# Routing tail and start of the dense expert phase on the vector engine: the first two U splits and the `dense_begun` signal are issued inside `routing`, and the shift by four becomes a two-tensor operation

A Trainium2 kernel in raw Bass, reviewed for correctness before it was run.

## The reference

~~~python
import jax, jax.numpy as jnp
from jax import lax
import numpy as np
D_MODEL = 1024
BATCH = 1
SEQ = 128
DEPTH = 2
DEC_BATCH = 1
DEC_SEQ = 512
PAST_LEN = 128
GRID_W = 64
N_MIXERS = 2
N_ATTN_LAYERS = (DEPTH + N_MIXERS - 1) // N_MIXERS
N_POOL_LAYERS = DEPTH // N_MIXERS
N_HEADS = 8
N_KV_HEADS = 2
HEAD_DIM = 128
GROUP = N_HEADS // N_KV_HEADS
QKV_DIM = (N_HEADS + 2 * N_KV_HEADS) * HEAD_DIM
ROPE_AXIS_DIM = HEAD_DIM // 2
ROPE_THETA = 10000.0
Q_BLOCK = 128
POOL_WINDOWS = (2, 4, 8, 16)
N_POOL_GROUPS = 4
POOL_GROUP_DIM = D_MODEL // N_POOL_GROUPS
PEER_HEADS = 8
PEER_N_KEYS = 128
PEER_N_EXPERTS = PEER_N_KEYS * PEER_N_KEYS
PEER_TOPK = 16
PEER_QUERY_DIM = 256
PEER_HALF = PEER_QUERY_DIM // 2
PEER_BLOCK = 128
EPS = 1e-6
kernel_name = "hybrid_dit_gqa_pool_peer_step"
def rmsnorm(x, g):
    xf = x.astype(jnp.float32)
    y = xf * lax.rsqrt(jnp.mean(xf * xf, axis=-1, keepdims=True) + EPS)
    return y.astype(x.dtype) * g
def adaln(cond, w, b):
    m = jax.nn.silu(cond) @ w + b
    return jnp.split(m, 6, axis=-1)
def modulate(x, g, shift, scale):
    return rmsnorm(x, g) * (1.0 + scale) + shift
def grid_rope_tables(n):
    rows = n // GRID_W
    row = jnp.repeat(jnp.arange(rows), GRID_W).astype(jnp.float32)
    col = jnp.tile(jnp.arange(GRID_W), rows).astype(jnp.float32)
    half = ROPE_AXIS_DIM // 2
    inv = jnp.power(ROPE_THETA, -jnp.arange(half, dtype=jnp.float32) / half)
    ar = row[:, None] * inv[None, :]
    ac = col[:, None] * inv[None, :]
    return (jnp.cos(ar), jnp.sin(ar), jnp.cos(ac), jnp.sin(ac))
def rotate(x, cos, sin):
    half = x.shape[-1] // 2
    cos = cos[:, None, :].astype(x.dtype)
    sin = sin[:, None, :].astype(x.dtype)
    x1, x2 = x[..., :half], x[..., half:]
    return jnp.concatenate([x1 * cos - x2 * sin, x1 * sin + x2 * cos], axis=-1)
def apply_rope2d(x, tables):
    cr, sr, cc, sc = tables
    return jnp.concatenate([rotate(x[..., :ROPE_AXIS_DIM], cr, sr),
                            rotate(x[..., ROPE_AXIS_DIM:], cc, sc)], axis=-1)
def qkv_proj(h, w_qkv, q_g, k_g):
    b, s, _ = h.shape
    qkv = h @ w_qkv
    nq = N_HEADS * HEAD_DIM
    nk = N_KV_HEADS * HEAD_DIM
    q = qkv[..., :nq].reshape(b, s, N_HEADS, HEAD_DIM)
    k = qkv[..., nq:nq + nk].reshape(b, s, N_KV_HEADS, HEAD_DIM)
    v = qkv[..., nq + nk:].reshape(b, s, N_KV_HEADS, HEAD_DIM)
    return rmsnorm(q, q_g), rmsnorm(k, k_g), v
def block_attention(q, k, v):
    b, s = q.shape[:2]
    nb = s // Q_BLOCK
    qb = q.reshape(b, nb, Q_BLOCK, N_KV_HEADS, GROUP, HEAD_DIM).transpose(1, 0, 2, 3, 4, 5)
    scale = HEAD_DIM ** -0.5
    def one(qi):
        sc = jnp.einsum('bqkgd,btkd->bkgqt', qi, k).astype(jnp.float32) * scale
        p = jax.nn.softmax(sc, axis=-1).astype(v.dtype)
        return jnp.einsum('bkgqt,btkd->bqkgd', p, v)
    o = lax.map(one, qb)
    return o.transpose(1, 0, 2, 3, 4, 5).reshape(b, s, N_HEADS * HEAD_DIM)
def pool_mixer(h, w, scale):
    b, s, _ = h.shape
    hf = h.astype(jnp.float32)
    t = jnp.arange(s)
    outs = []
    for j, win in enumerate(POOL_WINDOWS):
        xg = hf[..., j * POOL_GROUP_DIM:(j + 1) * POOL_GROUP_DIM]
        cs = jnp.concatenate([jnp.zeros((b, 1, POOL_GROUP_DIM), jnp.float32), jnp.cumsum(xg, axis=1)], axis=1)
        lo = jnp.clip(t - win // 2, 0, s)
        hi = jnp.clip(t + win // 2, 0, s)
        mean = (cs[:, hi] - cs[:, lo]) / (hi - lo).astype(jnp.float32)[None, :, None]
        outs.append((mean - xg).astype(h.dtype) @ w[j])
    return jnp.concatenate(outs, axis=-1) * scale
def peer(h, wq, keys, u, v):
    b, s, d = h.shape
    x = h.reshape(-1, d)
    t = x.shape[0]
    q = (x @ wq).reshape(t, PEER_HEADS, 2, PEER_HALF)
    sc = jnp.einsum('thpc,hpnc->thpn', q, keys).astype(jnp.float32)
    s_top, i_top = lax.top_k(sc, PEER_TOPK)
    cand = (s_top[:, :, 0, :, None] + s_top[:, :, 1, None, :]).reshape(t, PEER_HEADS, PEER_TOPK * PEER_TOPK)
    cs, ci = lax.top_k(cand, PEER_TOPK)
    i1 = jnp.take_along_axis(i_top[:, :, 0], ci // PEER_TOPK, axis=-1)
    i2 = jnp.take_along_axis(i_top[:, :, 1], ci % PEER_TOPK, axis=-1)
    idx = i1 * PEER_N_KEYS + i2
    g = jax.nn.softmax(cs, axis=-1).astype(h.dtype)
    nb = t // PEER_BLOCK
    xb = x.reshape(nb, PEER_BLOCK, d)
    ib = idx.reshape(nb, PEER_BLOCK, PEER_HEADS, PEER_TOPK)
    gb = g.reshape(nb, PEER_BLOCK, PEER_HEADS, PEER_TOPK)
    def one(args):
        xi, ii, gi = args
        a = jnp.einsum('thkd,td->thk', u[ii], xi)
        act = jax.nn.gelu(a, approximate=False) * gi
        return jnp.einsum('thk,thkd->td', act, v[ii])
    out = lax.map(one, (xb, ib, gb))
    return out.reshape(b, s, d)
def setup_inputs(seed: int = 0) -> dict:
    key = jax.random.key(seed)
    ks = jax.random.split(key, 24)
    f32 = jnp.float32
    nrm = lambda k, shp: jax.random.normal(k, shp, f32)
    return {
        "x_prompt": nrm(ks[0], (BATCH, SEQ, D_MODEL)),
        "x_sample": nrm(ks[1], (DEC_BATCH, DEC_SEQ, D_MODEL)),
        "cache_k": nrm(ks[2], (DEC_BATCH, N_ATTN_LAYERS, PAST_LEN, N_KV_HEADS, HEAD_DIM)),
        "cache_v": nrm(ks[3], (DEC_BATCH, N_ATTN_LAYERS, PAST_LEN, N_KV_HEADS, HEAD_DIM)),
        "c": nrm(ks[4], (DEC_BATCH, D_MODEL)),
        "c_ctx": nrm(ks[5], (D_MODEL,)),
        "ada_w": nrm(ks[6], (DEPTH, D_MODEL, 6 * D_MODEL)) * (0.5 * D_MODEL ** -0.5),
        "ada_b": nrm(ks[7], (DEPTH, 6 * D_MODEL)) * 0.02,
        "norm_mix_g": 1.0 + 0.1 * nrm(ks[8], (DEPTH, D_MODEL)),
        "norm_ffn_g": 1.0 + 0.1 * nrm(ks[9], (DEPTH, D_MODEL)),
        "final_norm_g": 1.0 + 0.1 * nrm(ks[10], (D_MODEL,)),
        "attn_w_qkv": nrm(ks[11], (N_ATTN_LAYERS, D_MODEL, QKV_DIM)) * D_MODEL ** -0.5,
        "attn_q_norm_g": 1.0 + 0.1 * nrm(ks[12], (N_ATTN_LAYERS, HEAD_DIM)),
        "attn_k_norm_g": 1.0 + 0.1 * nrm(ks[13], (N_ATTN_LAYERS, HEAD_DIM)),
        "attn_w_o": nrm(ks[14], (N_ATTN_LAYERS, N_HEADS * HEAD_DIM, D_MODEL)) * (N_HEADS * HEAD_DIM) ** -0.5,
        "pool_w": nrm(ks[15], (N_POOL_LAYERS, N_POOL_GROUPS, POOL_GROUP_DIM, POOL_GROUP_DIM)) * POOL_GROUP_DIM ** -0.5,
        "pool_scale": 1.0 + 0.1 * nrm(ks[16], (N_POOL_LAYERS, D_MODEL)),
        "peer_wq": nrm(ks[17], (DEPTH, D_MODEL, PEER_HEADS * PEER_QUERY_DIM)) * D_MODEL ** -0.5,
        "peer_keys": nrm(ks[18], (DEPTH, PEER_HEADS, 2, PEER_N_KEYS, PEER_HALF)) * PEER_HALF ** -0.5,
        "peer_u": nrm(ks[19], (DEPTH, PEER_N_EXPERTS, D_MODEL)) * D_MODEL ** -0.5,
        "peer_v": nrm(ks[20], (DEPTH, PEER_N_EXPERTS, D_MODEL)),
    }
def reference(x_prompt, x_sample, cache_k, cache_v, c, c_ctx, ada_w, ada_b, norm_mix_g, norm_ffn_g,
              final_norm_g, attn_w_qkv, attn_q_norm_g, attn_k_norm_g, attn_w_o, pool_w, pool_scale,
              peer_wq, peer_keys, peer_u, peer_v):
    x = x_prompt
    new_k_list = []
    new_v_list = []
    for i in range(DEPTH):
        sh1, sc1, g1, sh2, sc2, g2 = adaln(c_ctx, ada_w[i], ada_b[i])
        h = modulate(x, norm_mix_g[i], sh1, sc1)
        j = i // N_MIXERS
        if i % N_MIXERS == 0:
            q, k, v = qkv_proj(h, attn_w_qkv[j], attn_q_norm_g[j], attn_k_norm_g[j])
            new_k_list.append(k)
            new_v_list.append(v)
            mix = block_attention(q, k, v) @ attn_w_o[j]
        else:
            mix = pool_mixer(h, pool_w[j], pool_scale[j])
        x = x + g1 * mix
        h = modulate(x, norm_ffn_g[i], sh2, sc2)
        x = x + g2 * peer(h, peer_wq[i], peer_keys[i], peer_u[i], peer_v[i])
    y_prompt = rmsnorm(x, final_norm_g)
    new_k = jnp.stack(new_k_list, axis=1)
    new_v = jnp.stack(new_v_list, axis=1)
    x = x_sample
    tables = grid_rope_tables(x_sample.shape[1])
    for i in range(DEPTH):
        sh1, sc1, g1, sh2, sc2, g2 = [m[:, None, :] for m in adaln(c, ada_w[i], ada_b[i])]
        h = modulate(x, norm_mix_g[i], sh1, sc1)
        j = i // N_MIXERS
        if i % N_MIXERS == 0:
            q, k, v = qkv_proj(h, attn_w_qkv[j], attn_q_norm_g[j], attn_k_norm_g[j])
            q = apply_rope2d(q, tables)
            k = apply_rope2d(k, tables)
            k_all = jnp.concatenate([cache_k[:, j], k], axis=1)
            v_all = jnp.concatenate([cache_v[:, j], v], axis=1)
            mix = block_attention(q, k_all, v_all) @ attn_w_o[j]
        else:
            mix = pool_mixer(h, pool_w[j], pool_scale[j])
        x = x + g1 * mix
        h = modulate(x, norm_ffn_g[i], sh2, sc2)
        x = x + g2 * peer(h, peer_wq[i], peer_keys[i], peer_u[i], peer_v[i])
    y_sample = rmsnorm(x, final_norm_g)
    return (y_prompt, y_sample, new_k, new_v)
_drawn_inputs = setup_inputs
def setup_inputs(seed=0):
    import zlib
    import numpy as np
    out = dict(_drawn_inputs(seed))
    spreads = {}
    factors = {'attn_q_norm_g': 2.679}
    for name, (base, spread) in spreads.items():
        noise = np.random.default_rng([zlib.crc32(name.encode()), seed]).standard_normal(out[name].shape)
        drawn = base * np.exp(spread * noise) if base else spread * noise
        out[name] = __import__('jax').numpy.asarray(drawn.astype(out[name].dtype))
    for name, factor in factors.items():
        out[name] = (out[name] * factor).astype(out[name].dtype)
    return out
~~~

## The kernel before

This version passed the check below.

Parts that the change does not touch are left out, as marked.

~~~python
from contextlib import ExitStack
import numpy as np
import concourse.bass as bass
from concourse import mybir
ALU = mybir.AluOpType
ACT = mybir.ActivationFunctionType
AX = mybir.AxisListType
F32 = mybir.dt.float32
U32 = mybir.dt.uint32
P = 128
D = 1024
K = D // P
DEPTH = 2
TS, TP = 512, 128
T = TS + TP
TILES = T // P
SEGS = ((0, TS), (TS, T))
NH, NKV, HD = 8, 2, 128
KT = (P + TS) // P
SCALE = HD ** -0.5
EPS = 1e-6
WINDOWS = (2, 4, 8, 16)
PH, NKEY, TOPK = 8, 128, 16
HP = 2 * PH
BLOCKS = ((0, 1, 16), (1, 2, 8), (3, 4, 4), (7, 9, 2))
CANDS = sum(n * w for _, n, w in BLOCKS)
NCAND = CANDS - 1
NE = NKEY * NKEY
CH = 512
NADA = 6 * D // CH
NMIX = 2 * D // CH
PAD = 8
PW = PAD + TS + 2 * PAD + TP + PAD
PSEG = ((PAD, PAD + TS), (3 * PAD + TS, 3 * PAD + T))
LOWEST = -3.0e38
GT = 2
DT = TILES - GT
TD = DT * P
NG = GT * P
RING = 8
GROUP = 8
GROUPS = NKEY // GROUP
ITERS = GROUPS // 2
ROWS = NG // ITERS
PER = ROWS // GROUP
PAIRS = NKEY // 2
XCUT = 4
XK = K // XCUT
TB = 64
HOT = 4
SLOTS = 4
HALF = PH // 2
TH = T // 2
QG = NH // 2
UNITS = 2 * TILES
CHUNKS = 4 * TILES
SCR = 3
F32R = mybir.dt.float32r
O_C = 0
O_B = O_C + 2 * K
O_G = O_B + DEPTH * 6 * K
O_H = O_G + 5 * K
O_PS = O_H + 2
N_SMALL = O_PS + K
C_ID, C_ONE, C_ROT, C_IO, C_SEL = 0, P, 2 * P, 3 * P, 4 * P
C_TH = C_SEL + 2
C_RT = C_TH + TOPK
N_RT = sum(w - 1 for w in WINDOWS)
N_CONST = C_RT + N_RT
CG = 4
CW = P // CG
ADA_FIRST = [(0, j) for j in range(NMIX)]
ADA_MID = [(0, j) for j in range(NMIX, 5 * D // CH)]
ADA_LATER = ([(0, j) for j in range(5 * D // CH, NADA)] + [(1, j) for j in range(3 * D // CH)],
             [(1, j) for j in range(5 * D // CH, NADA)])
EARLY = [("ada",) + a for a in ADA_FIRST[2:]]
ADA_POOL = [(1, j) for j in range(3 * D // CH, 5 * D // CH)]
# ... lines 78 to 147 left out
def build(nc, ins, outs):
    xT_d, small_d, const_d, trig_d, ck_d, cv_d, ada_d, qkv_d, wo_d, pw_d, wq_d, keys_d, u_d, v_d, uT_d, vP_d = ins
    y_d, nk_d, nv_d = outs
    ORDER = order_of_units()
    A, Dn, Tn, Mn, Nn = {}, {}, {}, {}, {}
    BEFORE, R, R_END = {}, {}, {}
# ... lines 154 to 167 left out
    STORES, LAST_LOAD, SHARED = {}, {}, {}
# ... lines 169 to 188 left out
    CN = {c[0]: n for n, c in enumerate(chunks)}
    for unit, first_use in SHARED.items():
        CN[unit] = CN[first_use]
    with ExitStack() as ctx:
        def sb(name, shape, dt=F32, where=None):
            return (where or ctx).enter_context(nc.sbuf_tensor(name, shape, dt))
        def sem(name):
            return ctx.enter_context(nc.semaphore(name))
        bankA = [ctx.enter_context(nc.psum_tensor(f"bankA{i}", [P, 1024], F32)) for i in range(2)]
        bankD = [ctx.enter_context(nc.psum_tensor(f"bankD{i}", [P, 1024], F32)) for i in range(2)]
        gates_d = nc.dram_tensor("gates_scratch", [TD // TB, P, NKEY, TB], F32).ap()
# ... lines 200 to 214 left out
        a8 = sb("a8", [P, ROWS])
        idxc = sb("idxc", [P, 2, RING], U32)
        ident = const[:, C_ID:C_ID + P]
        ones = const[:, C_ONE:C_ONE + P]
# ... lines 219 to 222 left out
        with ExitStack() as front:
            std = sb("std", [P, T], where=front)
            keys = sb("keys", [P, HP, NKEY], where=front)
            adar = sb("adar", [P, 2, CH], where=front)
            wch = sb("wch", [P, 2, K * CH], where=front)
# ... lines 228 to 247 left out
            QT, OT = qT[:, 0:NH, :], qT[:, NH:2 * NH, :]
# ... lines 249 to 252 left out
                pair = flat[:, b * 2 * D:(b + 1) * 2 * D]
                return pair[:, 0:D], pair[:, D:2 * D]
            pw_split = [split_pair(olo.rearrange("p h t -> p (h t)"), b) for b in range(2)]
            vw_split = [split_pair(ohi.rearrange("p h t -> p (h t)")[:, D:NH * T], b) for b in range(2)]
            ow_split = [split_pair(headr, b) for b in range(2)]
            PT = sq[:, :, :].rearrange("p k t -> p (k t)").rearrange("p (b j q) -> p b j q", b=2, j=KT)
            with ExitStack() as rt:
                gbuf = sb("gbuf", [P, 2, NKEY, TB], where=rt)
                hot = sb("hot", [P, SLOTS, 2, HOT, P], where=rt)
                mask = sb("mask", [P, 2, HALF, TOPK, TOPK], where=rt)
                sc = sb("sc", [P, SCR, 4, NKEY], where=rt)
                sc2 = sb("sc2", [P, 8, NKEY], where=rt)
                cand = sb("cand", [P, HALF, CANDS], where=rt)
                cand2 = sb("cand2", [P, HALF, CANDS], where=rt)
                top = sb("top", [P, 2, HALF, TOPK], where=rt)
                topi = sb("topi", [P, 2, HALF, TOPK], U32, where=rt)
                topf = sb("topf", [P, 2, HALF, TOPK], where=rt)
                csv = sb("csv", [P, HALF, TOPK], where=rt)
                csi = sb("csi", [P, HALF, TOPK], U32, where=rt)
                pick = sb("pick", [P, 3, HALF * TOPK], U32, where=rt)
                low4 = sb("low4", [P, 1], U32, where=rt)
                i12 = sb("i12", [P, 2, 2, PH * TOPK], where=rt)
                gt = sb("gt", [P, 2, PH * TOPK], where=rt)
                pickT = sb("pickT", [P, 3, P], where=rt)
                qtok = sb("qtok", [P, CH], where=rt)
                qTt = sb("qTt", [P, CH], where=rt)
            with ExitStack() as pl:
                pads = sb("pads", [P, K, PW], where=pl)
                win2 = sb("win2", [P, 2, 2, PW], where=pl)
                adap = sb("adap", [P, len(ADA_POOL) - 1, K * CH], where=pl)
            with ExitStack() as dn:
                uraw = sb("uraw", [P, 2, 2 * D], where=dn)
                vraw = sb("vraw", [P, 2, 2 * D], where=dn)
                hh = sb("hh", [P, K, TD], F32R, where=dn)
                hl = sb("hl", [P, K, TD], F32R, where=dn)
                htok = sb("htok", [P, GT, D], where=dn)
                uh = sb("uh", [P, 2, D], F32R, where=dn)
                ul = sb("ul", [P, 2, D], F32R, where=dn)
                vh = sb("vh", [P, 2, D], F32R, where=dn)
                vl = sb("vl", [P, 2, D], F32R, where=dn)
                wt = sb("wt", [P, 2, TD], where=dn)
                wh = sb("wh", [P, 2, TD], F32R, where=dn)
                wl = sb("wl", [P, 2, TD], F32R, where=dn)
# ... lines 296 to 310 left out
        gpeak = bankD[0][:, 512 + P + PH:512 + P + PH + HALF]
        ytok = uraw[:, :, :].rearrange("p s d -> p (s d)")[:, 0:DT * D].rearrange("p (t d) -> p t d", d=D)
        abank = [bankA[0][:, 512 * i:512 * i + TD] for i in range(2)]
        ybank = [bankA[1], bankD[0], bankD[1]]
# ... lines 315 to 406 left out
        NSPLIT = NH + NKV + 2
        QFIRST = NKV + 2
# ... lines 409 to 433 left out
        def _(sp):
# ... lines 435 to 444 left out
            def store_gates(L, t):
                for half in range(2):
                    n = (L * DT + t) * 2 + half
                    sp.wait_ge(g_out, (n + 1) * (TB // HOT) + 2)
                    sp.dma_start(gates_d[2 * t + half], gbuf[:, half, :, :]).then_inc(stored[half], 16)
            def load_u(L, p, slot):
# ... lines 451 to 459 left out
            def expert_loads(L):
                def group(g, last=False):
                    for p in range(GROUP // 2):
                        q = g * GROUP + (2 * p + L * NKEY)
                        if not (last and p >= 2):
                            sp.wait_ge(ul_ready, q + (2 + 2))
                            load_u(L, g * (GROUP // 2) + (p + 2), p % 2)
                            sp.wait_ge(vl_ready, q + (2 + 2))
                            load_v(L, g * (GROUP // 2) + (p + 2), p % 2)
                        if p % 2 and not last:
                            sp.wait_ge(wm_ready, q + (2 + 4))
                            load_gates(g * GROUP + (2 * p + 6), p // 2)
                sp.wait_ge(stored[0], 16 * ((L + 1) * DT + 1))
                for p in range(2):
                    load_u(L, p, p)
                for p in range(2):
                    load_v(L, p, p)
                sp.wait_ge(stored[1], 16 * ((L + 1) * DT + 1))
                sp.wait_ge(r_full, R_END[L])
                load_gates(0, 0)
# ... lines 480 to 486 left out
            for n, (name, last) in enumerate(chunks):
# ... lines 488 to 520 left out
                if n in LAST_LOAD:
                    L = LAST_LOAD[n]
# ... lines 523 to 531 left out
        def _(pool):
            pool.sem_inc(hotg_ready, 1)
            for u in range(QFIRST):
                pool.wait_ge(whi_ready, u + 1)
                hi, lo = split_parts(u)
                pool.tensor_tensor(lo, split_source(u), hi.bitcast(F32), ALU.subtract).then_inc(wlo_first, 1)
            for L in range(DEPTH):
                if L == 1:
# ... lines 540 to 565 left out
                def scale_hot(t):
                    pool.wait_ge(pickT_ready, t + 1 + L * DT)
                    with pool.Fori(0, P // HOT // SLOTS) as k:
                        for b in range(SLOTS):
                            pool.wait_ge(hot_ready, (t + L * DT) * (P // HOT) + k * SLOTS + (b + 1))
                            pool.sem_inc(pool_passed, 1)
                            t0 = k * SLOTS * HOT + b * HOT
# ... lines 573 to 610 left out
        def _(act):
# ... lines 612 to 615 left out
            def turn_and_score(u):
                L = u // CHUNKS
# ... lines 618 to 621 left out
                act.wait_ge(sc_full, u + 1)
                act.copy(sc[:, u % SCR, :, :], scored[L].rearrange("p (c n) -> p c n", n=NKEY)).then_inc(sc_copied, 1)
            def exponent(L, t):
                act.wait_ge(gexp_in, L * TILES + t + 1)
                act.activation(gt[:, t % 2, :], gt[:, t % 2, :], ACT.Exp).then_inc(gexp_out, 1)
            def keep_gates(L, t):
                for half in range(2):
                    n0 = ((L * DT + t) * 2 + half) * (TB // HOT)
                    act.wait_ge(stored[half], 16 * (L * DT + t + 1))
                    with act.Fori(0, TB // HOT // 2) as k:
                        for b in range(2):
                            act.wait_ge(g_full, k * 2 + (n0 + b + 1 + SLOTS))
                            act.copy(gbuf[:, half, :, bass.ds(k * 2 * HOT + b * HOT, HOT)],
                                     bankD[1][:, b * 512:(b + 1) * 512].rearrange("p (t i) -> p i t", i=NKEY)
                                     ).then_inc(g_out, 1)
            def route(L):
                waiting = None
                for name in route_order(L):
                    kind = name[0]
                    if kind == "wq":
                        if waiting is not None:
                            turn_and_score(waiting)
                            if waiting == L * CHUNKS + 6:
# ... lines 645 to 656 left out
                    elif kind == "adat":
# ... lines 658 to 660 left out
                        act.copy(mod[:, name[1], j // 2, 4 * (j % 2):4 * (j % 2) + 4, :],
                                 ring[L][n % 2][:, 0:8].rearrange("p (m c) -> p m c", c=2)).then_inc(r_free, 1)
                    if waiting is not None:
                        turn_and_score(waiting)
                        waiting = None
                    if kind == "gates":
                        exponent(L, name[2] + 1)
                        keep_gates(L, name[2])
                    elif kind == "htok":
                        act.wait_ge(stored[1], 16 * ((L + 1) * DT + 1))
                        act.copy(hh[:, :, :], hT[:, :, 0:TD]).then_inc(split_h, 1)
                        for j in range(GT):
# ... lines 673 to 675 left out
            def experts(L):
                def split_u(q, b, c, n):
                    act.wait_ge(a_done, q + 1)
                    act.sem_inc(act_passed, 1)
                    act.wait_ge(uraw_ready[b], n * 16 + 16)
                    act.copy(uh[:, c, :], uraw[:, b, c * D:(c + 1) * D]).then_inc(uh_ready, 1)
                def group(g, last=False):
                    for c in range(GROUP):
# ... lines 684 to 699 left out
                for c in range(2):
                    split_u(L * NKEY + c, 0, c, L * (PAIRS // 2))
                act.wait_ge(dense_begun, L + 1)
                with act.Fori(0, ITERS) as g:
                    group(g)
# ... lines 705 to 708 left out
                group(GROUPS - 1, last=True)
                act.wait_ge(v_done, (L + 1) * NKEY + 2)
                act.copy(ytok[:, 0, :], ybank[0][:, :]).then_inc(yt_act, 1)
                act.copy(ytok[:, 2, :], ybank[2][:, :]).then_inc(yt_act, 1)
# ... lines 713 to 830 left out
        def _(v):
            steps = [0]
            def then(ins):
                steps[0] += 1
                ins.then_inc(step, 1)
                v.wait_ge(step, steps[0])
            def mark(ins):
                steps[0] += 1
                ins.then_inc(step, 1)
# ... lines 840 to 888 left out
            def weight_rest(u):
                v.wait_ge(whi_ready, u + 1)
                hi, lo = split_parts(u)
                v.tensor_tensor(lo, split_source(u), hi.bitcast(F32), ALU.subtract).then_inc(wlo_ready, 1)
            def head_rest(h):
                v.wait_ge(ohi_ready, h + 1)
                v.tensor_tensor(olo[:, h, :], OT[:, h, :], ohi[:, h, :].bitcast(F32), ALU.subtract).then_inc(olo_ready, 1)
            def update(name, m, gate_of, segs=SEGS, halves=False):
                n = Dn[name]
# ... lines 898 to 988 left out
            def pooling():
                v.wait_ge(pads_zeroed, 1)
                edge = C_RT
                for j, win in enumerate(WINDOWS):
# ... lines 993 to 1001 left out
                        s, d, cur = 2 * s, 1 - d, win2[:, d, :, :]
                    for a, b in PSEG:
                        sides = [(a - half, half, edge)]
                        if half > 1:
                            sides.append((b - win + 1, half - 1, edge + half))
                        for p0, n, c in sides:
                            last = v.tensor_tensor(cur[:, :, p0:p0 + n], cur[:, :, p0:p0 + n],
                                                   const[:, c:c + n].unsqueeze(1).to_broadcast([P, 2, n]), ALU.mult)
                    then(last)
                    edge += win - 1
                    for c, (a, b) in enumerate(SEGS):
                        q0, q1 = PSEG[c]
                        last = v.scalar_tensor_tensor(out=sq[:, 2 * j:2 * j + 2, a:b], in0=cur[:, :, q0 - half:q1 - half],
                                                      scalar=1.0 / win, in1=centre[:, :, q0:q1],
                                                      op0=ALU.mult, op1=ALU.subtract)
                    last.then_inc(pooled_ready, 1)
                    if j:
                        for m in (2 * j - 2, 2 * j - 1):
                            update(("pool", m), m, (1, 2))
                for m in (K - 2, K - 1):
                    update(("pool", m), m, (1, 2))
            def routing(L):
                by_tile = lambda x: x[:, :].rearrange("p (s t) -> p t s", t=GT)
                heads = lambda x: x.rearrange("p (h k) -> p h k", k=TOPK)
                def search(t, p):
                    hf = half_at(t, p)
                    u0 = (L * TILES + t) * 4 + 2 * p
                    s = L * UNITS + 2 * t + p
                    found = [0] * 8
                    for some in ((0,), (1,)) if t == 0 and p == 0 else ((0, 1),):
                        sets = [(4 * j + i, j, i, i % 2, 2 * half_at(t, j) + i // 2) for j in some for i in range(4)]
                        seen, left = {}, {}
                        for n, j, i, c, h in sets:
                            if i == 0:
                                v.wait_ge(sc_copied, u0 + j + 1)
                            seen[n] = mark(v.max(top[:, c, h, 0:8], sc[:, (u0 + j) % SCR, i, :]))
                        for n, j, i, c, h in sets:
                            v.wait_ge(step, seen[n])
                            v.max_index(topi[:, c, h, 0:8], top[:, c, h, 0:8], sc[:, (u0 + j) % SCR, i, :])
                        for n, j, i, c, h in sets:
                            last = v.match_replace(out=sc2[:, n, :], in_to_replace=top[:, c, h, 0:8],
                                                   in_values=sc[:, (u0 + j) % SCR, i, :], imm_value=LOWEST)
                            if i == 3:
                                last.then_inc(sc_used, 1)
                            else:
                                left[n] = mark(last)
                        for n, j, i, c, h in sets:
                            if i == 3:
                                v.wait_ge(sc_used, u0 + j + 1)
                            else:
                                v.wait_ge(step, left[n])
                            seen[n] = mark(v.max(top[:, c, h, 8:16], sc2[:, n, :]))
                        for n, j, i, c, h in sets:
                            v.wait_ge(step, seen[n])
                            found[n] = mark(v.max_index(topi[:, c, h, 8:16], top[:, c, h, 8:16], sc2[:, n, :]))
                    if t == TILES - 1 and p == 0:
                        row_numbers(t - 1)
                    o = 0
                    for i0, ni, w in BLOCKS:
                        last = v.tensor_tensor(cand[:, :, o:o + ni * w].rearrange("p t (a b) -> p t a b", b=w),
                                               top[:, 0, :, i0:i0 + ni].unsqueeze(3).to_broadcast([P, HALF, ni, w]),
                                               top[:, 1, :, 0:w].unsqueeze(2).to_broadcast([P, HALF, ni, w]), ALU.add)
                        o += ni * w
                    summed = mark(last)
                    if s:
                        v.wait_ge(mask_scaled, s)
                    v.wait_ge(step, found[7])
                    v.tensor_copy(topf[:, 1, :, :], topi[:, 1, :, :])
                    v.wait_ge(step, summed)
                    most = [mark(v.max(csv[:, h, 0:8], cand[:, h, 0:NCAND])) for h in range(HALF)]
                    for h in range(HALF):
                        v.wait_ge(step, most[h])
                        v.max_index(csi[:, h, 0:8], csv[:, h, 0:8], cand[:, h, 0:NCAND])
                    peaks = mark(v.tensor_copy(gpeak, csv[:, :, 0]))
                    rest = [mark(v.match_replace(out=cand2[:, h, 0:NCAND], in_to_replace=csv[:, h, 0:8],
                                                 in_values=cand[:, h, 0:NCAND], imm_value=LOWEST)) for h in range(HALF)]
                    for h in range(HALF):
                        v.wait_ge(step, rest[h])
                        most[h] = mark(v.max(csv[:, h, 8:16], cand2[:, h, 0:NCAND]))
                    for h in range(HALF):
                        v.wait_ge(step, most[h])
                        last = v.max_index(csi[:, h, 8:16], csv[:, h, 8:16], cand2[:, h, 0:NCAND])
                    chosen = mark(last)
                    ci = csi[:, :, :].rearrange("p t k -> p (t k)")
                    n = HALF * TOPK
                    v.wait_ge(step, peaks)
                    last = v.tensor_tensor(heads(gt[:, t % 2, hf * n:(hf + 1) * n]), csv[:, :, :],
                                           gpeak.unsqueeze(2).to_broadcast([P, HALF, TOPK]), ALU.subtract)
                    if p:
                        last.then_inc(gexp_in, 1)
                    before = t - 1 if t and not p else None
                    if before is not None:
                        v.wait_ge(gexp_out, L * TILES + t)
                        added = mark(v.tensor_reduce(gsum, heads(gt[:, before % 2, :]), AX.X, ALU.add))
                    v.wait_ge(step, chosen)
                    block = mark(v.tensor_scalar(pick[:, 0, :], ci, 4, None, ALU.logical_shift_right))
                    if before is not None:
                        v.wait_ge(step, added)
                        turned_over = mark(v.reciprocal(gsum, gsum))
                    if s:
                        v.wait_ge(mask_done, s)
                    v.tensor_tensor(mask[:, 0, :, :, :].rearrange("p t k a -> p (t k) a"),
                                    ci.unsqueeze(2).to_broadcast([P, n, TOPK]),
                                    first_of.unsqueeze(1).to_broadcast([P, n, TOPK]), ALU.is_ge)
                    v.wait_ge(step, block)
                    width = mark(v.tensor_tensor(pick[:, 1, :], low4[:, :].to_broadcast([P, n]), pick[:, 0, :],
                                                 ALU.logical_shift_right))
                    if before is not None:
                        v.wait_ge(step, turned_over)
                        share(before)
                    base = topf[:, 0, :, 0:1]
                    if L and t >= DT:
                        v.tensor_scalar(base, topi[:, 0, :, 0:1], float(L * NKEY), None, ALU.add)
                    else:
                        v.tensor_copy(base, topi[:, 0, :, 0:1])
                    v.wait_ge(step, width)
                    within = mark(v.tensor_tensor(pick[:, 2, :], ci, pick[:, 1, :], ALU.bitwise_and))
                    v.tensor_tensor(topf[:, 0, :, 1:TOPK], topi[:, 0, :, 1:TOPK], topi[:, 0, :, 0:TOPK - 1], ALU.subtract)
                    v.wait_ge(step, within)
                    v.tensor_tensor(mask[:, 1, :, :, :].rearrange("p t k a -> p (t k) a"),
                                    pick[:, 2, :].unsqueeze(2).to_broadcast([P, n, TOPK]),
                                    iota[:, 0:TOPK].unsqueeze(1).to_broadcast([P, n, TOPK]), ALU.is_equal
                                    ).then_inc(mask_ready, 1)
                def share(t):
                    g3 = heads(gt[:, t % 2, :])
                    out = g3 if t < DT else heads(by_tile(gate)[:, t - DT, :])
                    v.tensor_tensor(out, g3, gsum.unsqueeze(2).to_broadcast([P, PH, TOPK]), ALU.mult
                                    ).then_inc(routed, 1)
                def normalise(t):
# ... lines 1131 to 1134 left out
                def row_numbers(t):
                    i1, i2 = i12[:, t % 2, 0, :], i12[:, t % 2, 1, :]
                    v.wait_ge(mask_done, L * UNITS + 2 * t + 2)
                    v.scalar_tensor_tensor(out=by_tile(idx)[:, t - DT, :], in0=i1, scalar=float(NKEY), in1=i2,
                                           op0=ALU.mult, op1=ALU.add).then_inc(idx_ready, 1)
                def one_hots(t):
                    v.wait_ge(pickT_full, t + 1 + L * DT)
                    v.wait_ge(hotg_ready, (t + L * DT) * (P // HOT) + 1)
                    v.tensor_copy(pickT[:, :, :], bankD[0][:, 0:3 * P].rearrange("p (j t) -> p j t", j=3)
                                  ).then_inc(pickT_ready, 1)
                    v.wait_ge(pickT_ready, t + 1 + L * DT)
                    with v.Fori(0, P // HOT // SLOTS) as k:
                        for b in range(SLOTS):
                            n = (t + L * DT) * (P // HOT) + k * SLOTS + b
                            t0 = k * SLOTS * HOT + b * HOT
                            v.wait_ge(g_full, n + 1)
                            v.sem_inc(dve_passed, 1)
                            v.tensor_tensor(
                                hot[:, b, :, :, :],
                                pickT[:, 0:2, bass.ds(t0, HOT)].unsqueeze(3).to_broadcast([P, 2, HOT, P]),
                                iotap.unsqueeze(1).unsqueeze(1).to_broadcast([P, 2, HOT, P]), ALU.is_equal
                            ).then_inc(hot_ready, 1)
                    v.wait_ge(hot_ready, (t + 1 + L * DT) * (P // HOT))
                if L == 0:
                    v.wait_ge(out_done, 32)
                v.memset(low4[:, :], TOPK - 1)
                then(v.tensor_copy(iotap, iota))
                for t in range(TILES):
                    search(t, 0)
                    search(t, 1)
                    if 1 <= t <= DT:
                        one_hots(t - 1)
                v.wait_ge(mask_ready, (L + 1) * UNITS)
                for c in range(2):
                    last = v.tensor_tensor(mask[:, c, :, :, :], mask[:, c, :, :, :],
                                           topf[:, c, :, :].unsqueeze(2).to_broadcast([P, HALF, TOPK, TOPK]), ALU.mult)
                last.then_inc(mask_scaled, 1)
                v.wait_ge(mask_scaled, (L + 1) * UNITS)
                t = TILES - 1
                for c in range(2):
                    last = v.tensor_reduce(heads(i12[:, t % 2, c, HALF * TOPK:PH * TOPK]), mask[:, c, :, :, :], AX.X, ALU.add)
                last.then_inc(mask_done, 1)
                row_numbers(t)
                normalise(t)
                v.wait_ge(idx_ready, (L + 1) * GT)
                v.wait_ge(routed, (L + 1) * TILES)
            def experts(L):
                def split_u(q, b, c):
                    v.wait_ge(uh_ready, q + 1)
                    v.tensor_tensor(ul[:, c, :], uraw[:, b, c * D:(c + 1) * D], uh[:, c, :].bitcast(F32), ALU.subtract
                                    ).then_inc(ul_ready, 1)
                def u_row(g, r):
                    n = (g + L * 2 * ITERS) * (ROWS // RING) + r // RING
                    v.wait_ge(row_ready[r % RING], n * 16 + 16)
                    v.tensor_tensor_reduce(out=row_buf[r % RING], in0=row_buf[r % RING], in1=htok[:, r % GT, :],
                                           scale=1.0, scalar=0.0, op0=ALU.mult, op1=ALU.add,
                                           accum_out=a8[:, r:r + 1]).then_inc(rows_free, 1)
                def v_row(g, r):
                    it = g - ITERS + (L * 2 + 1) * ITERS
                    v.wait_ge(row_ready[r % RING], (it * (ROWS // RING) + r // RING) * 16 + 16)
                    v.wait_ge(rows_free, it * ROWS + (RING + r - 1))
                    v.scalar_tensor_tensor(out=acc[:, r % GT, :], in0=row_buf[r % RING], scalar=a8[:, r:r + 1],
                                           in1=acc[:, r % GT, :], op0=ALU.mult, op1=ALU.add).then_inc(rows_free, 1)
                def group(g, row, last=False):
                    for c in range(GROUP):
                        q = g * GROUP + (c + L * NKEY)
                        b = c // 2 % 2
                        v.wait_ge(gelu_ready, q + 3)
                        v.wait_ge(gp_ready[c // 4], (g + L * GROUPS) * 16 + 16)
                        w3 = wt[:, c % 2, :].rearrange("p (b t) -> p b t", t=TB)
                        v.tensor_tensor(w3, w3, gp[c // 4][:, :, c % 4, :], ALU.mult).then_inc(wm_ready, 1)
                        v.wait_ge(vh_ready, q + 1)
                        v.tensor_tensor(vl[:, c % 2, :], vraw[:, b, c % 2 * D:(c % 2 + 1) * D],
                                        vh[:, c % 2, :].bitcast(F32), ALU.subtract).then_inc(vl_ready, 1)
                        v.wait_ge(wh_ready, q + 1)
                        v.tensor_tensor(wl[:, c % 2, :], wt[:, c % 2, :], wh[:, c % 2, :].bitcast(F32), ALU.subtract
                                        ).then_inc(wl_ready, 1)
                        row(g, c * PER)
                        row(g, c * PER + 1)
                        if not (last and c >= GROUP - 2):
                            split_u(q + 2, 1 - b, c % 2)
                        row(g, c * PER + 2)
                        row(g, c * PER + 3)
                v.wait_ge(g_out, (L + 1) * DT * (P // HOT) + 2)
                v.sem_inc(dense_begun, 1)
                for c in range(2):
                    split_u(L * NKEY + c, 0, c)
                v.wait_ge(htok_ready, (L + 1) * GT)
                with v.Fori(0, ITERS) as g:
                    group(g, u_row)
                    v.wait_ge(rows_free, g * ROWS + (L * 2 * ITERS * ROWS + ROWS + RING))
                    v.tensor_copy(aval[:, bass.ds(g * ROWS, ROWS)], a8[:, :]).then_inc(step, 1)
                    v.wait_ge(step, g + (steps[0] + 1))
                    v.sem_inc(dve_passed, 1)
                steps[0] += ITERS
                v.sem_inc(u_done, 1)
                v.wait_ge(r_full, R_END[L])
                then(v.memset(acc[:, :, :], 0.0))
                v.wait_ge(gelu_done, L + 1)
                then(v.tensor_tensor(actg[:, :], actg[:, :], gate[:, :], ALU.mult))
                def v_group(g, last=False):
                    it = g - ITERS + (L * 2 + 1) * ITERS
                    v.wait_ge(rows_free, it * ROWS + RING)
                    i0 = (g - ITERS) * ROWS
                    v.tensor_copy(a8[:, :], actg[:, i0:i0 + ROWS] if last else actg[:, bass.ds(i0, ROWS)]
                                  ).then_inc(step, 1)
                    v.wait_ge(step, g - ITERS + (steps[0] + 1))
                    v.sem_inc(dve_passed, 1)
                    group(g, v_row, last)
                with v.Fori(ITERS, GROUPS - 1) as g:
# ... lines 1245 to 1248 left out
                if L == 0:
                    modulation(1, 0, 3, (0,))
                v.wait_ge(v_done, (L + 1) * NKEY + 2)
                v.tensor_copy(ytok[:, 1, :], ybank[1][:, :]).then_inc(yt_dve, 1)
                v.wait_ge(rows_free, RING + (L + 1) * 2 * NG)
# ... lines 1254 to 1256 left out
            then(v.memset(epsb[:, :], EPS))
            v.sem_inc(rows_free, RING)
            v.sem_inc(ul_ready, 2)
            v.sem_inc(vl_ready, 2)
            v.sem_inc(wl_ready, 2)
            v.sem_inc(wm_ready, 4)
            v.wait_ge(small_ready, 16)
            v.wait_ge(const_ready, 16)
# ... lines 1265 to 1276 left out
            norm(4)
        @block.tensor
        def _(pe):
            def chunk(name, cols=CH):
# ... lines 1281 to 1297 left out
            def turn(u):
                L = u // CHUNKS
# ... lines 1300 to 1305 left out
            def score(u):
                L = u // CHUNKS
# ... lines 1308 to 1316 left out
            def gates(L, t):
                with pe.Fori(0, P // HOT // SLOTS) as k:
                    for b in range(SLOTS):
                        n = k * SLOTS + ((L * DT + t) * (P // HOT) + b)
                        pe.wait_ge(g_out, n + 1)
                        pe.wait_ge(hotg_ready, n + 2)
                        o = b % 2 * 512
# ... lines 1324 to 1327 left out
            def picks(L, t):
# ... lines 1329 to 1332 left out
                if L * DT + t:
                    pe.wait_ge(pickT_ready, L * DT + t)
                pe.transpose(bankD[0][:, 0:P], i12[:, t % 2, 0, :], ident)
                pe.transpose(bankD[0][:, P:2 * P], i12[:, t % 2, 1, :], ident)
                pe.transpose(bankD[0][:, 2 * P:3 * P], gt[:, t % 2, :], ident).then_inc(pickT_full, 1)
            def route(L):
                waiting = None
                for name in route_order(L):
                    kind = name[0]
# ... lines 1342 to 1346 left out
                    if kind == "wq":
                        w = chunk(name)
                        t = name[2]
                        for k in range(K):
                            if t == 0 and name[3] == 0:
                                pe.wait_ge(h_ready, (1 + 2 * L) * K + k + 1)
                            last = pe.matmul(bank, hT[:, k, t * P:(t + 1) * P], w[:, k, :], start=k == 0, stop=k == K - 1)
                            if waiting is not None and k == 0:
                                turn(waiting)
                            if waiting is not None and k == 2:
                                score(waiting)
                        last.then_inc(r_full, 1)
# ... lines 1359 to 1370 left out
                    elif kind == "adat":
# ... lines 1372 to 1375 left out
                        last.then_inc(r_full, 1)
                    if waiting is not None:
                        turn(waiting)
                        score(waiting)
                        waiting = None
                    if kind == "gates":
                        gates(L, name[2])
                    elif kind == "htok":
                        pe.wait_ge(g_out, (L + 1) * DT * (P // HOT) + 2)
                        pe.wait_ge(sc_copied, (L + 1) * CHUNKS)
                        for j in range(GT):
# ... lines 1387 to 1390 left out
            def experts(L):
                def scan(q, c):
                    pe.wait_ge(gelu_ready, q + 1)
                    pe.wait_ge(ul_ready, q + 3)
                    for k in range(K):
                        hi, lo = uh[:, c, k * P:(k + 1) * P], ul[:, c, k * P:(k + 1) * P]
# ... lines 1397 to 1658 left out
def kernel(x_prompt, x_sample, cache_k, cache_v, c, c_ctx, ada_w, ada_b, norm_mix_g, norm_ffn_g,
# ... lines 1660 to 1691 left out
    in_aps = [nc.dram_tensor("in_" + n, a.shape, F32, kind="ExternalInput").ap() for n, a in ins.items()]
    out_aps = [nc.dram_tensor("out_" + n, s, F32, kind="ExternalOutput").ap() for n, s in outs.items()]
# ... lines 1694 to 1700 left out
~~~

## The change

The change lets the tensor engine begin the dense expert scan while the vector engine still finishes the last routing unit. `split_u` moves out of `experts`. Its first two calls, with the `g_out` wait and the `dense_begun` signal, are placed directly after the search loop, ahead of the last mask scaling, index reduction and gate normalisation. The block number `ci >> 4` is now computed by `tensor_tensor` against a one-column constant `four`, in the same form as the neighbouring shift that uses `low4`.

~~~diff
--- before.py
+++ after.py
@@ -270,8 +270,9 @@
                 csv = sb("csv", [P, HALF, TOPK], where=rt)
                 csi = sb("csi", [P, HALF, TOPK], U32, where=rt)
                 pick = sb("pick", [P, 3, HALF * TOPK], U32, where=rt)
                 low4 = sb("low4", [P, 1], U32, where=rt)
+                four = sb("four", [P, 1], U32, where=rt)
                 i12 = sb("i12", [P, 2, 2, PH * TOPK], where=rt)
                 gt = sb("gt", [P, 2, PH * TOPK], where=rt)
                 pickT = sb("pickT", [P, 3, P], where=rt)
                 qtok = sb("qtok", [P, CH], where=rt)
@@ -1019,8 +1020,12 @@
                         for m in (2 * j - 2, 2 * j - 1):
                             update(("pool", m), m, (1, 2))
                 for m in (K - 2, K - 1):
                     update(("pool", m), m, (1, 2))
+            def split_u(q, b, c):
+                v.wait_ge(uh_ready, q + 1)
+                v.tensor_tensor(ul[:, c, :], uraw[:, b, c * D:(c + 1) * D], uh[:, c, :].bitcast(F32), ALU.subtract
+                                ).then_inc(ul_ready, 1)
             def routing(L):
                 by_tile = lambda x: x[:, :].rearrange("p (s t) -> p t s", t=GT)
                 heads = lambda x: x.rearrange("p (h k) -> p h k", k=TOPK)
                 def search(t, p):
@@ -1093,9 +1098,9 @@
                     if before is not None:
                         v.wait_ge(gexp_out, L * TILES + t)
                         added = mark(v.tensor_reduce(gsum, heads(gt[:, before % 2, :]), AX.X, ALU.add))
                     v.wait_ge(step, chosen)
-                    block = mark(v.tensor_scalar(pick[:, 0, :], ci, 4, None, ALU.logical_shift_right))
+                    block = mark(v.tensor_tensor(pick[:, 0, :], ci, four[:, :].to_broadcast([P, n]), ALU.logical_shift_right))
                     if before is not None:
                         v.wait_ge(step, added)
                         turned_over = mark(v.reciprocal(gsum, gsum))
                     if s:
@@ -1157,14 +1162,19 @@
                     v.wait_ge(hot_ready, (t + 1 + L * DT) * (P // HOT))
                 if L == 0:
                     v.wait_ge(out_done, 32)
                 v.memset(low4[:, :], TOPK - 1)
+                v.memset(four[:, :], 4)
                 then(v.tensor_copy(iotap, iota))
                 for t in range(TILES):
                     search(t, 0)
                     search(t, 1)
                     if 1 <= t <= DT:
                         one_hots(t - 1)
+                v.wait_ge(g_out, (L + 1) * DT * (P // HOT) + 2)
+                v.sem_inc(dense_begun, 1)
+                for c in range(2):
+                    split_u(L * NKEY + c, 0, c)
                 v.wait_ge(mask_ready, (L + 1) * UNITS)
                 for c in range(2):
                     last = v.tensor_tensor(mask[:, c, :, :, :], mask[:, c, :, :, :],
                                            topf[:, c, :, :].unsqueeze(2).to_broadcast([P, HALF, TOPK, TOPK]), ALU.mult)
@@ -1178,12 +1188,8 @@
                 normalise(t)
                 v.wait_ge(idx_ready, (L + 1) * GT)
                 v.wait_ge(routed, (L + 1) * TILES)
             def experts(L):
-                def split_u(q, b, c):
-                    v.wait_ge(uh_ready, q + 1)
-                    v.tensor_tensor(ul[:, c, :], uraw[:, b, c * D:(c + 1) * D], uh[:, c, :].bitcast(F32), ALU.subtract
-                                    ).then_inc(ul_ready, 1)
                 def u_row(g, r):
                     n = (g + L * 2 * ITERS) * (ROWS // RING) + r // RING
                     v.wait_ge(row_ready[r % RING], n * 16 + 16)
                     v.tensor_tensor_reduce(out=row_buf[r % RING], in0=row_buf[r % RING], in1=htok[:, r % GT, :],
@@ -1214,12 +1220,8 @@
                         if not (last and c >= GROUP - 2):
                             split_u(q + 2, 1 - b, c % 2)
                         row(g, c * PER + 2)
                         row(g, c * PER + 3)
-                v.wait_ge(g_out, (L + 1) * DT * (P // HOT) + 2)
-                v.sem_inc(dense_begun, 1)
-                for c in range(2):
-                    split_u(L * NKEY + c, 0, c)
                 v.wait_ge(htok_ready, (L + 1) * GT)
                 with v.Fori(0, ITERS) as g:
                     group(g, u_row)
                     v.wait_ge(rows_free, g * ROWS + (L * 2 * ITERS * ROWS + ROWS + RING))
~~~

## The check

The check is the build for the chip, then a run in the instruction-level simulator with its race detector on. The run must end, and the outputs must be finite and agree with the reference within bounds. The ways it can end:

A. it passes
B. a data race: two accesses to the same memory (SBUF, PSUM or DRAM) that nothing orders, a PSUM bank conflict among them
C. a semaphore race: a wait that different increments can meet, or an increment or clear that is not ordered with a wait and can change what the wait sees
D. deadlock or hang: instructions wait on each other for ever, whether the build finds the cycle, the simulator stops, or the run times out
E. NaN or inf turns up in an output or on the way
F. wrong values: finite, but they differ from the reference by more than the check allows
G. a read of memory that was never written or still holds another tile's data, or an access out of bounds
H. the build refuses the kernel: no space, an operand or instruction that the hardware rules do not allow, or a check of the builder such as low-precision accumulation
I. the chip stops the program with an error

## The review, before the run

**Overlay of `rt` and `dn` (highest risk).** Both stacks open in turn at the same level of `front`, so they share a base address.
- `rt` per partition: `gbuf` 0–64 KiB, `hot` 64–80, `mask` 80–88, `sc` 88–94, `sc2` 94–98, then `cand` and the small tiles.
- `dn` per partition: `uraw`+`vraw` 0–32 KiB, `hh`+`hl`+`htok` 32–64, `uh` 64–72, `ul` 72–80, `vh` 80–88, `vl` 88–96, `wt` 96–99, `wh` 99–102, `wl` 102–105.

So `uh`/`ul` lie on `hot`, and `vh` lies exactly on `mask`.

**`ul` over `hot`.** Safe. The moved block keeps `v.wait_ge(g_out, (L + 1) * DT * (P // HOT) + 2)`. That count follows every PE read of `hot`, and all `one_hots` calls precede it.

**`vh` over `mask`.** This is the doubtful place. Previously `dense_begun` rose after `routing` had ended with `v.wait_ge(routed, ...)`, so all routing reads were complete. Now it rises before these accesses:
- the two multiplies that read and write `mask[:, c, ...]`;
- the two `tensor_reduce` reads of `mask`;
- `row_numbers(t)` and `normalise(t)`.

ACT passes `act.wait_ge(dense_begun, L + 1)` and enters `group(0)`, where it must write `vh[:, 0, :]`. That is the 4 KiB of `mask[:, 0]`.

The other semaphores do not close the gap:
- `uraw`/`vraw` loads depend on `stored[0]`, not on the vector tail.
- The chain `ul_ready` → PE scan → `a_done` → ACT now also starts before the tail.
- The first vector signal after the tail that ACT would need is `wm_ready`, which gates `wh`.

The vector engine waits for `vh_ready` before `wh_ready`, so the natural ACT order is `vh` first and `wh` after `wm_ready`. The ACT group body is not shown, so this order is inferred.

The existence of `dense_begun` fits that inference. `gelu` into `wt` was already ordered through `ul_ready` and `a_done`, and `wh` through `wm_ready`. An early `vh` copy is what now needs a separate gate.

In time, ACT is released at `dense_begun`, while the vector engine still has two 1024-element splits, two 1024-element multiplies and two reductions to do. The accesses should overlap in fact as well as lack an order. Corrupted mask values would also give wrong indices, but the race detector should report first.

**`wt`, `wh`, `wl`, `vl`.** `wt` covers the end of `sc2` and the start of `cand`. Both are finished in `search(4, 1)`, whose `found` and `chosen` marks are waited on. `wh` covers `topf`, which the tail still reads, but it should follow `wm_ready`. The vector engine writes `wl` and `vl` itself, later.

**PSUM.** The earlier scan writes `abank` in `bankA[0]`; the visible tail uses `gsum`, which is in `bankD[0]`. Value matmuls into `bankD[0]` need `wl` and `vl`, made after the tail. Safe.

**Deadlock.** The vector engine now waits on `uh_ready` before its tail. ACT needs `stored`, `a_done`, `uraw_ready` and its route work. Its last `gexp_in` comes from `search(4, 1)`, which is already issued. `store_gates` depends on `g_out`. No visible wait closes a cycle.

**Counts.** Per layer there are still two initial `ul_ready` increments and one `dense_begun` increment. `q = L * NKEY + c` is unchanged, and no call is duplicated.

**Shift by `four`.** U32 operands, a `[P, n]` broadcast and a logical shift, as in the existing `low4` line. `four` is memset before `then(v.tensor_copy(iotap, iota))`, the same protection `low4` has. `n` is assigned before use. Values match.

**Space.** `four` adds one column and shifts `i12`, `gt`, `pickT`, `qtok` and `qTt` slightly. A refusal would need SBUF to be full to the last bytes.

**Least trust:** `v.sem_inc(dense_begun, 1)` ahead of the `mask` multiplies, against ACT's first `vh` write.

Chances: A 16%, B 71%, C 2%, D 3%, E 1%, F 3%, G 1%, H 3%, I 0%.

Forecast: B.

## The result

The version failed with a data race.

~~~text
RaceCondition: Single-core race (core 0)
WRITE(vh) without proper synchronization with prior op READ(mask) which is DVE instruction #1206, but this WRITE is only synchronized with DVE instructions through #1202.
Prior Instruction I-6465 : DVE TensorReduce wait:S[mask_scaled]>=10 out=[dt.float32@i12_set+64:[[512, 128], [1, 64]]] in=[dt.float32@mask_set:[[2048, 128], [16, 64], [1, 16]]] op=AluOpType.add axis=AxisListType.X 
Current Instruction I-2997 : ACT TensorCopy wait:S[vraw_ready0]>=R[Activation_tmp_2994] out=[dt.float32r@vh_set:[[2048, 128], [1, 1024]]] in=[dt.float32@vraw_set:[[4096, 128], [1, 1024]]]  update:S[vh_ready]++1
~~~

## The repair

A later version passed the same check. Against the failing version:

~~~diff
--- before.py
+++ after.py
@@ -1165,32 +1165,32 @@
                 v.memset(low4[:, :], TOPK - 1)
                 v.memset(four[:, :], 4)
                 then(v.tensor_copy(iotap, iota))
                 for t in range(TILES):
                     search(t, 0)
                     search(t, 1)
                     if 1 <= t <= DT:
                         one_hots(t - 1)
                 v.wait_ge(g_out, (L + 1) * DT * (P // HOT) + 2)
-                v.sem_inc(dense_begun, 1)
                 for c in range(2):
                     split_u(L * NKEY + c, 0, c)
                 v.wait_ge(mask_ready, (L + 1) * UNITS)
                 for c in range(2):
                     last = v.tensor_tensor(mask[:, c, :, :, :], mask[:, c, :, :, :],
                                            topf[:, c, :, :].unsqueeze(2).to_broadcast([P, HALF, TOPK, TOPK]), ALU.mult)
                 last.then_inc(mask_scaled, 1)
                 v.wait_ge(mask_scaled, (L + 1) * UNITS)
                 t = TILES - 1
                 for c in range(2):
                     last = v.tensor_reduce(heads(i12[:, t % 2, c, HALF * TOPK:PH * TOPK]), mask[:, c, :, :, :], AX.X, ALU.add)
                 last.then_inc(mask_done, 1)
                 row_numbers(t)
+                v.sem_inc(dense_begun, 1)
                 normalise(t)
                 v.wait_ge(idx_ready, (L + 1) * GT)
                 v.wait_ge(routed, (L + 1) * TILES)
             def experts(L):
                 def u_row(g, r):
                     n = (g + L * 2 * ITERS) * (ROWS // RING) + r // RING
                     v.wait_ge(row_ready[r % RING], n * 16 + 16)
                     v.tensor_tensor_reduce(out=row_buf[r % RING], in0=row_buf[r % RING], in1=htok[:, r % GT, :],
                                            scale=1.0, scalar=0.0, op0=ALU.mult, op1=ALU.add,
~~~

## Which parts matter

Each of these was run through the same check:

- only the part of the repair at lines 1174 to 1174 (from `v.sem_inc(dense_begun, 1)`) of the failing version: deadlocked ("DeadlockException: Deadlock detected! / simulate(): machine quiescent with 5 timeline(s) still parked — deadlock: /   core 0 I-12168: parked on SemWait { wait: SyncWait { sync_type: semaphore, id: 186, ant_name: Some("vl_ready"), wait_mode: sem_ge_imm, wait_value: Some(3), wait_reg: None }, receive_overhead_ns: 12 }")
- only the part of the repair at lines 1188 to 1188 (from `normalise(t)`) of the failing version: failed with a data race, as before

## Why

**The fault.** The failing version raises `v.sem_inc(dense_begun, 1)` right after the search loop in `routing`. At that point the vector engine has not yet multiplied and reduced the last unit's `mask`. Directly before its group loop ACT waits on that signal: `act.wait_ge(dense_begun, L + 1)`.

**Why the two names share bytes.** `rt` and `dn` are opened one after the other at the same level, so their tiles overlay.
- In `rt`, `gbuf` takes 64 KiB per partition and `hot` 16 KiB, so `mask` starts at 80 KiB and takes 8 KiB.
- In `dn`, `uraw` and `vraw` take 32 KiB, `hh`, `hl` and `htok` another 32 KiB, and `uh` and `ul` 16 KiB. So `vh` also starts at 80 KiB and takes 8 KiB.
- `vh[:, 0, :]` and `mask[:, 0, ...]` are therefore the same 4 KiB.

**The tool's message.** The read waits for `mask_scaled` at 10. That is `(L + 1) * UNITS` with L = 0 and UNITS = 10, so this is the first layer. Its output starts at `i12_set+64`, which is `HALF * TOPK` with `t % 2` = 0 and c = 0. So the read is the first of the two `tensor_reduce` calls in the tail. The write is ACT's copy from `vraw` to the first half of `vh`.

ACT is ordered after DVE #1202, while the read is #1206. Counting back from the read over data instructions gives the second multiply, the first multiply, the second `split_u` and the first `split_u`. If the numbers count only those, #1202 is the first `split_u`. That fits the path through `pe.wait_ge(ul_ready, q + 3)`: two preset increments plus that split make 3. This reading of the numbering is an inference. Nothing ACT had waited for covers the multiplies or the reductions.

**The repair.** It moves the signal behind `row_numbers(t)`. That helper first waits `v.wait_ge(mask_done, L * UNITS + 2 * t + 2)`, which is 10 in the first layer with t = 4. The second reduction gives the last of those increments through `last.then_inc(mask_done, 1)`. When `dense_begun` rises, both reductions are therefore done with `mask`. This is a real order between the accesses, not a way to quiet the checker.

**Both lines are needed, as the runs of parts show.**
- Adding the late signal without removing the early one still raced, because the early increment alone satisfies ACT's `L + 1`.
- Removing the early one without adding the late one deadlocked, because nothing raised `dense_begun`. ACT's wait stands before its group loop, in which `vh` is filled. DVE's first `vl` subtraction comes after `routing`, behind `v.wait_ge(vh_ready, q + 1)`. With the preset of 2, that subtraction is the third `vl_ready` increment. The reported waiter needs 3. Its own line is not among those printed and its engine is not named.

**What the repair leaves in place.** The early `split_u` calls, the move of that helper and the `four` operand all stay in the version that passed. `ul` overlays `hot`, whose last PE reads the retained `g_out` wait covers.

**Not settled.** The message calls the read the prior operation, so it does not show that any value was spoiled. The run stopped at the first pair, so whether the second reduction or the multiplies would also be reported is not run.

## On a chip

It can do harm on a chip: if ACT's copy lands before the reductions have read `mask`, the last unit's `i12`, and from it `idx`, come out wrong and wrong expert rows are used. This rests on the code's overlay and on the Trainium skill's page "Trainium Architecture — The Big Picture", which calls unsynchronised access to the same memory by the parallel engines a real hazard. Whether the timing on a chip makes them collide is not shown.

## The review in hindsight

The review named the cause and the letter. The step that decided it was laying out `rt` and `dn` in KiB, which put `vh` on `mask`. It then asked which vector instructions now stand behind `v.sem_inc(dense_begun, 1)`, and it listed the two `tensor_reduce` reads, of which the tool reported the first. It also used the need for a separate gate to infer that ACT copies `vh` early, and it marked that as an inference because the group body is left out.

One sentence went further than its evidence: "The accesses should overlap in fact as well as lack an order." It compared the vector engine's remaining work with an ACT release time. It did not count what ACT must still do before the `vh` copy. The tool lists the reduction as the prior instruction, and ACT was already ordered after DVE #1202. Both allow the copy to have come later than the reads in that run. The forecast did not need the sentence, since the missing order alone is what the detector reports.

## What to carry to other kernels

When a signal is moved earlier to gain overlap, list every instruction it used to follow, and check each of their operands against everything the released engine reads or writes. Where two groups of tiles are overlaid in one region, do this by byte offset and not by name, since here `vh` and `mask` share no name but share every byte. A completion signal that guards reused memory must not rise before the last reader has completed. When it is moved, the old increment must go, because a leftover early one satisfies the same wait.
